# A change to a kernel

A Trainium2 kernel in raw Bass. Each change is traced through the code before it is run; then its result is given, and at the end why.

## The inputs

From the reference program:

~~~python
D_MODEL = 1024
BATCH = 1
SEQ = 256
DEPTH = 1
N_MEM = 256
SC_WIDTH = D_MODEL
SC_KERNEL = 3
CF_WIDTH = D_MODEL
CF_KERNEL = 31
XA_HEADS = 4
XA_HEAD_DIM = D_MODEL // XA_HEADS
PEER_HEADS = 8
PEER_NKEYS = 128
PEER_TOPK = 16
PEER_QDIM = 256
PEER_HALF = PEER_QDIM // 2
PEER_EXPERTS = PEER_NKEYS * PEER_NKEYS
PEER_CHUNK = 128
IN_COLS = 3 * SC_WIDTH + 2 * CF_WIDTH + 2 * D_MODEL
EPS = 1e-6
N_HEADS_A = 8
N_KV_A = 2
HEAD_DIM_A = 64
WINDOW = 128
BLOCK = 128
N_HEADS_B = 8
QK_NOPE = 64
QK_ROPE = 32
V_DIM_B = 64
Q_LORA = 256
KV_LORA = 128
ROPE_THETA = 10000.0
D_FF = 4 * D_MODEL
WIDTH_A = N_HEADS_A * HEAD_DIM_A
WIDTH_B = N_HEADS_B * V_DIM_B
KV_WIDTH_A = N_KV_A * HEAD_DIM_A
Q_HEAD_B = QK_NOPE + QK_ROPE
KV_HEAD_B = QK_NOPE + V_DIM_B
SPLITS = (D_MODEL, D_MODEL, WIDTH_A, KV_WIDTH_A, KV_WIDTH_A, Q_LORA, KV_LORA, QK_ROPE)
D_IN = int(sum(SPLITS))
SPLIT_IDX = tuple(int(i) for i in np.cumsum(SPLITS)[:-1])
_drawn_inputs = setup_inputs
def setup_inputs(seed=0):
    out = dict(first_inputs(seed))
    for name, value in second_inputs(seed + 1).items():
        if name != "x":
            out[name + "_2"] = value
    return out
def setup_inputs(seed=0):
    import zlib
    import numpy as np
    out = dict(_drawn_inputs(seed))
    spreads = {}
    factors = {'cf_b_pw1': 2.769,
     'cf_ln_g': 2.745,
     'cf_ln_b': 2.704,
     'norm_xa_g': 5.932,
     'norm_mem_g': 4.809,
     'q_a_norm_2': 7.439,
     'kv_a_norm_2': 4.657,
     'post_norm_mix_2': 3.743,
     'pre_norm_mlp_2': 12.825,
     'post_norm_mlp_2': 16.539,
     'sinks_2': 5.993}
    for name, (base, spread) in spreads.items():
        noise = np.random.default_rng([zlib.crc32(name.encode()), seed]).standard_normal(out[name].shape)
        drawn = base * np.exp(spread * noise) if base else spread * noise
        out[name] = __import__('jax').numpy.asarray(drawn.astype(out[name].dtype))
    for name, factor in factors.items():
        out[name] = (out[name] * factor).astype(out[name].dtype)
    return out
~~~

## The kernel

This version passes the check below. Parts that the changes do not touch are left out, as marked.

~~~python
from contextlib import ExitStack
import concourse.bass as bass
from concourse import mybir
F32, F32R, BF16 = mybir.dt.float32, mybir.dt.float32r, mybir.dt.bfloat16
I32, U32 = mybir.dt.int32, mybir.dt.uint32
ALU = mybir.AluOpType
ACT = mybir.ActivationFunctionType
AX = mybir.AxisListType.X
P = 128
SEQ = 256
D = 1024
DT = D // P
NC = SEQ // P
# ... lines 14 to 16 left out
PH, NKEYS, TOPK = 8, 128, 16
HA, HDA, KVA = 8, 64, 2
HB, NOPE, ROPE = 8, 64, 32
QHB, KVHB = NOPE + ROPE, 128
FF = 4096
RING, SLOT = 3, 2048
LEAD = 2
PAIRS = PH // 2
SEEN = 3 * P
ROWS_EARLY, ROWS_LATE = 5, 11
GROUP = 4
DIAGS = 8
LAST_GROUPS = ((0, 4), (4, 8), (8, 12), (12, 14), (14, 15), (15, 16))
FH = FF // P // 2
# ... lines 31 to 54 left out
def gate_tile(t):
    return ("ga", "gb")[t // DT], t % DT
def plan():
    p, split = [], {}
    def add(weight, blocks, name, per, engine, first=0):
        for n, b in enumerate(blocks):
            p.append((weight, b, [(name, first + n * per + j) for j in range(per)], engine))
    def other(name, n, engine, first=0):
        p.append((None, 0, [(name, first + i) for i in range(n)], engine))
    for b in range(4):
        add("w_in", [16 + b], "g", 2, "act", 2 * b)
        add("w_in", [12 + b], "a", 2, "dve", 2 * b)
    for b in range(4):
        add("w_in", [4 + b], "c", 2, "act", 2 * b)
        add("w_in", [8 + b], "x", 2, "dve", 2 * b)
        add("w_in", [b], "b", 2, "dve", 2 * b)
    add("w_in", range(20, 24), "gsc", 2, "act")
    add("w_in", range(24, 28), "gcf", 2, "act")
# ... lines 73 to 80 left out
    for pair in range(PAIRS):
        add("w_peer_q", [2 * pair, 2 * pair + 1], "pq", 2, "act", 4 * pair)
# ... lines 83 to 85 left out
    p.append(("w_in_2_tail", 0, [("ckv", 0), ("kr", 0)], "act"))
    add("w_in_2", [11], "cq", 2, "act")
    other("kv_square", 1, "act")
    p.append(("w_in_2", 10, [("ka", 0), ("va", 0), ("va", 1)], "act"))
# ... lines 90 to 93 left out
    for i in range(HA + HB + 3):
# ... lines 95 to 98 left out
        elif i == 1:
            p.append(("w_kv_b_2", 0, [("kn", h) for h in range(HB)], "act"))
        elif i == 2:
            other("vb", 4, "act")
        elif i == 3:
            other("krot", 1, "dve")
            p.append(("w_q_b_2", 0, [("qb", h) for h in range(HB // 2)], "act"))
        elif i == 4:
            other("qb", HB // 2, "act", HB // 2)
        elif i in ROTATED:
            other("qrot", 2, "dve", ROTATED[i])
        for t in GATE_TILES.get(i, ()):
            if t % 2 == 0:
                split[gate_tile(t + 1)] = "w_in_2", t // 2
                p.append(("w_in_2", t // 2, [gate_tile(t)], "act"))
            else:
                p.append((None, 0, [gate_tile(t)], "act"))
# ... lines 116 to 118 left out
    for half in range(2):
        add("w_up_2", range(8 * half, 8 * half + 8), "up", 2, "dve", FH * half)
        add("w_down_2", range(half, 16, 2), "down", 1, ("act", "dve")[half], 8 * half)
    return p, split
PLAN, SECOND_OF = plan()
LOADS = [(weight, b) for weight, b, _, _ in PLAN if weight]
LOAD_AT = {key: i for i, key in enumerate(LOADS)}
TILES = [(name, i, engine) for _, _, tiles, engine in PLAN for name, i in tiles]
TILE_AT = {(name, i): t for t, (name, i, _) in enumerate(TILES)}
LOAD_OF = {tile: LOAD_AT[weight, b] for weight, b, tiles, _ in PLAN if weight for tile in tiles}
LOAD_OF.update((tile, LOAD_AT[key]) for tile, key in SECOND_OF.items())
LAST_TILE = [max(TILE_AT[tile] for tile in LOAD_OF if LOAD_OF[tile] == i) for i in range(len(LOADS))]
FREE_ORDER = []
_seen = {"act": 0, "dve": 0}
for _, _, _e in TILES:
    _seen[_e] += 1
    FREE_ORDER.append((_e, _seen[_e]))
BEFORE_GATHERS = LOAD_OF["pq", 15]
DVE_BUSY = ([("w_in", b) for b in (*range(12), *range(20, 28))]
# ... lines 138 to 147 stand in the diff
    WHOLE_USE[_i] = 1 + sum(WHOLE_SLOT[_j] == _at for _j in WHOLE[:_n])
    OCCUPANT[_at] = _i
def slots_of(i):
    first = (i - (BEFORE_GATHERS - RING + 1)) % RING
    return i % RING, RING + 2 * first, RING + 2 * first + 1
LO_BY, HI_COUNT, RAW_COUNT = [], [], []
_seen = {"dve": 0, "pool": 0}
for _i in range(len(LOADS)):
    HI_COUNT.append(_i + 1 - sum(_j <= _i for _j in WHOLE))
    RAW_COUNT.append(sum(_j % RING == _i % RING and _j not in WHOLE for _j in range(_i + 1)))
    if _i in WHOLE:
        LO_BY.append(None)
        continue
    _e = "pool" if _i % 3 == 2 and _i not in BY_DVE or LOADS[_i] in DVE_BUSY else "dve"
    _seen[_e] += 1
    LO_BY.append((_e, _seen[_e]))
NORMS = [("mix", 8), ("mem", 8), ("ln_mean", 8), ("ln_var", 8), ("xa", 8), ("peer", 8), ("post_mix", 8), ("mlp", 8), ("post_mlp", 8)]
SQUARES = [(name, k) for name, k in NORMS if name != "ln_mean"]
ROOTS = [name for name, _ in NORMS if name != "ln_mean"]
NORM_AT = {name: i for i, (name, _) in enumerate(NORMS)}
NORMED = {}
_n = 0
for _name, _k in NORMS:
    if _name not in ("ln_mean", "xa", "mlp"):
        _n += _k
        NORMED[_name] = _n
SPLITS = {"h1": (8, 0, 0, None), "mem": (8, 1, 0, None), "sc": (8, 0, 0, ("gcf", 7)), "pw": (8, 1, 0, ("k", 7)),
          "merge": (8, 0, 0, ("sc", 7)), "xa": (8, 1, 0, ("pw", 7)), "o": (8, 0, 0, ("mix", 7)),
          "peer": (8, 1, 0, ("q", 7)), "oa": (4, 1, 0, ("qb", 7)), "ob": (4, 1, 4, ("qb", 7)),
          "wo": (8, 0, 0, ("gb", 7)), "mlp": (8, 1, 0, ("ob", 7)), "hid0": (FH, 2, 0, None),
          "hid1": (FH, 2, 0, ("down", 7))}
# ... lines 179 to 183 left out
SCALED = ("xa", "mlp")
# ... lines 185 to 191 left out
def two_blocks(nc, T):
    ctx = ExitStack()
    with ctx:
        def sem(name):
            return ctx.enter_context(nc.semaphore(name))
        def sb(name, words, dt=F32):
            return ctx.enter_context(nc.sbuf_tensor(name, [P, words], dt))
# ... lines 199 to 212 left out
        eps = sb("eps", 1)
# ... lines 214 to 229 left out
        sink_e = sb("sink_e", 2 * NC)
        row_all = sb("row_all", 2 * NC)
        row_inv = sb("row_inv", 2 * NC)
        def shared(*tensors):
            with ExitStack() as scope:
                return [scope.enter_context(nc.sbuf_tensor(name, [P, words], dt)) for name, words, dt in tensors]
        K2 = 2 * TOPK
        (rows_late,) = shared(("rows_late", ROWS_LATE * 2 * D, F32))
        raw = sb("raw", RING * SLOT)
        w_hi = sb("w_hi", RING * SLOT, F32R)
        w_lo = sb("w_lo", RING * SLOT, F32R)
        x_hi_b, x_lo_b = sb("x_hi_b", W, F32R), sb("x_lo_b", W, F32R)
        (rows_early, scores, q_peer, cand, top_v, top_i, top_f, fin_v, fin_i, part_i, part_f, pick, expert, gates,
         gsum, stage, pre, gel, weight) = shared(
            ("rows_early", ROWS_EARLY * 2 * D, F32), ("scores", NC * PAIRS * 4 * NKEYS, F32), ("q_peer", 8 * SEQ, F32),
            ("cand", 4 * NKEYS, F32), ("top_v", 2 * K2, F32), ("top_i", 2 * K2, U32), ("top_f", 2 * K2, F32),
# ... lines 246 to 251 stand in the diff
            ("sig", W, F32),
            ("cf_in", DT * CFW, F32),
            ("cx_in", DT * CXW, F32),
            ("c_buf", W, F32),
            ("cf_acc", W, F32), ("gate_sc", W, F32), ("gate_cf", W, F32))
        k_mem, v_mem, q_x, o_x, mem_raw = cf_in[:, 0:W], cx_in[:, 0:NC * D], c_buf, sig, cf_acc
        h_tok = squares
        square_gains, diag = h_norm[:, 0:D], h_norm[:, D:D + DIAGS * P]
# ... lines 260 to 266 left out
        def h_piece(c, k):
            return squares[:, c * D + k * P:c * D + (k + 1) * P]
# ... lines 269 to 272 left out
        late_places = list(range(RING))
        for load in range(BEFORE_GATHERS - RING + 1, BEFORE_GATHERS + 1):
            late_places += [RING + load % RING, 2 * RING + load % RING]
        late_places += [3 * RING, 3 * RING + 1]
        def expert_rows(k):
            if k < ROWS_EARLY:
                return rows_early[:, k * 2 * D:(k + 1) * 2 * D]
            at = late_places[k - ROWS_EARLY]
            return rows_late[:, at * 2 * D:(at + 1) * 2 * D]
        (gate_a, gate_b, q_a, k_a, v_a, c_q, c_kv, k_r, q_b, k_b, v_b, o_a, alibi) = shared(
            ("gate_a", W, F32), ("gate_b", W, F32), ("q_a", 4 * SEQ, F32), ("k_a", KVA * SEQ, F32),
            ("v_a", NC * P, F32), ("c_q", 2 * SEQ, F32), ("c_kv", SEQ, F32), ("k_r", SEQ, F32),
            ("q_b", HB * SEQ, F32), ("k_b", HB * SEQ, F32), ("v_b", NC * D, F32), ("o_a", 4 * SEQ, F32),
# ... lines 286 to 289 left out
        SEEN_BY = (slice(0, P), slice(P, SEEN))
        o_b = q_a
        (hid_hi, hid_lo, hid) = shared(("hid_hi", FH * SEQ, F32R), ("hid_lo", FH * SEQ, F32R), ("hid", 4 * SEQ, F32))
        x_hi.append(hid_hi)
        x_lo.append(hid_lo)
        psum = [ctx.enter_context(nc.psum_tensor(f"bank{i}", [P, 512], F32)) for i in range(8)]
        ACC = psum[0:4]
        STAT, SCORE, TRANS = psum[4], psum[5:7], (psum[7], psum[4])
        Y_ACC = [psum[5:7], (psum[4], psum[7])]
        H_STAT, X_STAT = psum[5], psum[6]
# ... lines 300 to 304 left out
        def k_of(name, lo=0, hi=None):
            at = CONST_AT[name]
            n = dict(CONSTS)[name]
            return const[:, at + lo:at + (n if hi is None else hi)]
# ... lines 309 to 313 left out
        raw_landed = [sem(f"raw_landed{i}") for i in range(RING)]
        whole_landed = [sem(f"whole_landed{i}") for i in range(SLOTS)]
# ... lines 316 to 328 left out
        acc_ready = sem("acc_ready")
# ... lines 330 to 362 left out
        rows_free = sem("rows_free")
# ... lines 364 to 386 left out
        def wait_tile(eng, name, i):
            eng.wait_ge(acc_ready, TILE_AT[name, i] + 1)
        def ring(buf, i):
            words = T[LOADS[i][0]].shape[2]
            return buf[:, (i % RING) * SLOT:(i % RING) * SLOT + words]
        def wait_halves_free(eng, i):
            if i >= RING and i - RING not in WHOLE:
                eng.wait_ge(acc_ready, LAST_TILE[i - RING] + 1)
            elif i - RING in WHOLE:
                eng.wait_ge(acc_ready, max(LAST_TILE[OCCUPANT[at]] for at in slots_of(i)[1:]) + 1)
        def w_lo_split(eng, api, i):
            eng.wait_ge(w_hi_ready, HI_COUNT[i])
            wait_halves_free(eng, i)
# ... lines 400 to 407 stand in the diff
            sp.dma_start(x_res[:].rearrange("p (t s) -> p t s", t=DT),
                         T["x_t"].rearrange("(t p) s -> p t s", p=P)).then_inc(x_landed, 16)
            def load(i):
                name, b = LOADS[i]
                if i >= RING and i - RING not in WHOLE:
                    engine, n = LO_BY[i - RING]
                    sp.wait_ge(w_lo_ready[engine], n)
                elif i - RING in WHOLE:
                    sp.wait_ge(acc_ready, LAST_TILE[OCCUPANT[i % RING]] + 1)
                sp.dma_start(ring(raw, i), T[name][b]).then_inc(raw_landed[i % RING], 16)
# ... lines 418 to 427 stand in the diff
            load(1)
            sp.dma_start(const[:], T["consts"]).then_inc(const_landed, 16)
            sp.dma_start(mem_raw.rearrange("p (t s) -> p t s", t=DT),
                         T["mem_t"].rearrange("(t p) s -> p t s", p=P)).then_inc(mem_landed, 16)
            sp.dma_start(pos_i, T["positions_2"].to_broadcast([P, SEQ])).then_inc(pos_landed, 16)
            sp.dma_start(pos_ci[:], T["positions_col"]).then_inc(pos_landed, 16)
            sp.dma_start(subkeys[:].rearrange("p (a n) -> p a n", a=2), T["subkeys_t"].rearrange("a c n -> c a n")).then_inc(subkeys_landed, 16)
            for i in range(2, BEFORE_GATHERS + 1):
                load(i)
            for i in WHOLE:
                load_whole(i)
            for i in range(WHOLE.stop, len(LOADS)):
                load(i)
            for half in range(2):
                tiles = slice(half * DT // 2, (half + 1) * DT // 2)
                sp.wait_ge(residual_added, DT + tiles.stop)
                sp.dma_start(T["out_t"].rearrange("(t p) s -> p t s", p=P)[:, tiles],
                             x_res[:].rearrange("p (t s) -> p t s", t=DT)[:, tiles]).then_inc(out_stored, 16)
            sp.wait_ge(out_stored, 32)
        @block.gpsimd
        def _(pool):
            g = nc.gpsimd
            g.memset(mean_d[:], 1.0 / D).then_inc(filled, 1)
# ... lines 451 to 456 left out
            g.memset(eps[:], EPS).then_inc(filled, 1)
            n_lo = [0]
            def subtract_to(last):
                while n_lo[0] <= min(last, len(LOADS) - 1):
                    if n_lo[0] not in WHOLE and LO_BY[n_lo[0]][0] == "pool":
# ... lines 462 to 464 left out
            def gathers(head, stage_at, first=False):
# ... lines 466 to 468 left out
                for k in range(TOPK):
                    if first:
                        if k == ROWS_EARLY:
                            for load in range(BEFORE_GATHERS - RING + 1, BEFORE_GATHERS + 1):
                                engine, n = LO_BY[load]
                                pool.wait_ge(w_lo_ready[engine], n)
                        elif k >= ROWS_EARLY + RING and (k - ROWS_EARLY - RING) % 2 == 0:
                            step = min((k - ROWS_EARLY - RING) // 2, RING - 1)
                            pool.wait_ge(acc_ready, LAST_TILE[BEFORE_GATHERS - RING + 1 + step] + 1)
                    else:
                        pool.wait_ge(rows_free, head * TOPK + (k + 1 - TOPK + DIAGS))
                        pool.sem_inc(slot_seen, 1)
                    g.indirect_dma_start(out=expert_rows(k), out_offset=None, in_=T["peer_uv"],
# ... lines 482 to 498 left out
            subtract_to(len(LOADS))
        @block.tensor
        def _(pe):
            tile = [0]
            def open_tile(name, i):
                t = tile[0]
                assert TILE_AT[name, i] == t, (name, i, t)
                if t >= 4:
                    engine, n = FREE_ORDER[t - 4]
                    pe.wait_ge(acc_freed[engine], n)
                tile[0] += 1
                return ACC[t % 4]
            def slot(name, b):
                i = LOAD_AT[name, b]
                engine, n = LO_BY[i]
                pe.wait_ge(w_lo_ready[engine], n)
                return ring(w_hi, i), ring(w_lo, i)
            def whole_slot(name, b):
                i = LOAD_AT[name, b]
                pe.wait_ge(whole_landed[WHOLE_SLOT[i]], 16 * WHOLE_USE[i])
                return whole(i)
            def linear_whole(name, which, wname, b, cols, lo=0, rows=P):
                w = whole_slot(wname, b)
                for j, i in enumerate(which):
                    out = open_tile(name, i)
                    for k in range(DT):
                        at = k * cols + lo + j * P
                        pe.wait_ge(h_ready, DT + k + 1)
                        mm = nc.tensor.matmul(by_chunk(out[0:rows, 0:SEQ]), w[:, at:at + rows], h_tile(k),
                                              start=(k == 0), stop=(k == DT - 1))
                    mm.then_inc(acc_ready, 1)
            def halves(x, k, cols=slice(0, SEQ)):
                _, pair, first, _ = SPLITS[x]
                pe.wait_ge(x_lo_ready, split_count(x, k))
                return ct(x_hi[pair], first + k)[:, cols], ct(x_lo[pair], first + k)[:, cols]
            def three(out, stationary, moving, first, last):
                (s_hi, s_lo), (m_hi, m_lo) = stationary, moving
                nc.tensor.matmul(out, s_hi, m_hi, start=first, stop=False)
                nc.tensor.matmul(out, s_hi, m_lo, start=False, stop=False)
                return nc.tensor.matmul(out, s_lo, m_hi, start=False, stop=last)
            def linear(name, which, wname, b, x, kt, cols, lo=0, rows=P, first_k=0, after=None):
                w = slot(wname, b)
                for j, i in enumerate(which):
                    out = open_tile(name, i)
                    for k in range(kt):
                        at = k * cols + lo + j * P
                        mm = three(out[0:rows, 0:SEQ], [half[:, at:at + rows] for half in w],
                                   halves(x, first_k + k), k == 0, k == kt - 1)
# ... lines 547 to 554 stand in the diff
                kt = NORMS[n][1]
                for k in range(kt) if only is None else only:
                    if k == 0 and n >= 1 and NORMS[n - 1][0] == "ln_mean":
                        pe.wait_ge(centred, DT)
                    elif k == 0 and n >= 1:
                        pe.wait_ge(rooted, ROOTS.index(NORMS[n - 1][0]) + 1)
                    ready(k)
                    mm = nc.tensor.matmul(STAT[:, 0:SEQ], ones[:], ct(src, k), start=(k == 0), stop=(k == kt - 1))
                    if k == kt - 1:
                        mm.then_inc(stat_ready, 1)
            def stat_sq(name, ones=mean_d, only=None):
                stat(name, lambda k: pe.wait_ge(squared, square_count(name, k)), squares, ones, only)
            def stat_after(name):
                def after(i):
                    if i >= 2:
                        stat_sq(name, only=[i - 2])
                    if i == DT - 1:
                        stat_sq(name, only=[i - 1, i])
                return after
            def attend_memory():
                for i in range(XH + 3):
                    if i < XH:
                        if i >= 2:
                            pe.wait_ge(s_exp, NC * (i - 1))
                        for c in range(NC):
                            for k in range(2):
                                mm = nc.tensor.matmul(ct(SCORE[i % 2], c), ct(q_x, 2 * i + k)[:, c * P:(c + 1) * P],
                                                      ct(k_mem, 2 * i + k), start=(k == 0), stop=(k == 1))
                        mm.then_inc(s_ready, 1)
                    if 2 <= i < XH + 2:
# ... lines 585 to 588 left out
                        for m in range(2):
                            for c in range(NC):
                                mm = nc.tensor.transpose(ct(TRANS[u % 2], m * NC + c, P),
                                                         ct(probs, u % 2, U2)[:, c * SEQ + m * P:c * SEQ + (m + 1) * P], ident)
                        mm.then_inc(pt_ready, 1)
                    if i >= 3:
                        u = i - 3
                        pe.wait_ge(pt_copied, u + 1)
                        out = open_tile("xpv", u)
                        for d in range(2):
                            for m in range(2):
                                at = m * D + u * XHD + d * P
                                mm = nc.tensor.matmul(ct(out, d), v_mem[:, at:at + P], ct(ct(probs_t, u % 2, U2), m),
                                                      start=(m == 0), stop=(m == 1))
                        mm.then_inc(acc_ready, 1)
            def scores(u):
# ... lines 605 to 614 left out
                for c in range(NC):
                    mm = nc.tensor.matmul(SCORE[u % 2][:, SEEN_BY[c]], q[:, c * P:(c + 1) * P], k[:, 0:(c + 1) * P],
                                          start=True, stop=True)
                mm.then_inc(s_ready, 1)
            def transpose_probs(u):
                pe.wait_ge(p_ready, u + 1)
                pe.wait_ge(pt_copied, u - 1)
                for n in range(3):
                    mm = nc.tensor.transpose(ct(TRANS[u % 2], n, P), ct(seen(probs, u), n, P), ident)
                mm.then_inc(pt_ready, 1)
            def sum_values(u):
# ... lines 626 to 628 left out
                out = open_tile(PV_TILES[kind], h)
                if kind == "a":
                    r = slice(HDA * (h % 2), HDA * (h % 2) + HDA)
                    values, row, at, width = v_a, P, (h // 4) * HDA, HDA
                else:
                    r = slice(NOPE * (h % 2), NOPE * (h % 2) + NOPE)
                    values, row, at, width = v_b, D, h * KVHB + NOPE, NOPE
                nc.tensor.matmul(out[r, 0:SEQ], values[:, at:at + width], pt[:, 0:SEQ], start=True, stop=False)
                nc.tensor.matmul(out[r, P:SEQ], values[:, row + at:row + at + width], pt[:, SEQ:SEEN],
                                 start=False, stop=True).then_inc(acc_ready, 1)
# ... lines 639 to 645 stand in the diff
            for b in range(4):
                for name, first in (("c", 4), ("x", 8), ("b", 0)):
                    linear(name, range(2 * b, 2 * b + 2), "w_in", first + b, "h1", DT, 256)
            for name, first in (("gsc", 20), ("gcf", 24)):
                for b in range(4):
                    linear(name, range(2 * b, 2 * b + 2), "w_in", first + b, "h1", DT, 256)
            for b in range(4):
                w = slot("w_kv", 4 + b)
                for c in range(NC):
                    out = open_tile("v", NC * b + c)
                    for k in range(DT):
                        mm = three(out[:, 0:256], halves("mem", k, slice(c * P, (c + 1) * P)),
                                   [half[:, k * 256:(k + 1) * 256] for half in w], k == 0, k == DT - 1)
                    mm.then_inc(acc_ready, 1)
            layer("k", "w_kv", "mem")
            stat("ln_mean", lambda k: pe.wait_ge(cf_ready, k + 1), cf_acc)
            for b in range(4):
                linear("sc", range(2 * b, 2 * b + 2), "sc_w_out", b, "sc", DT, 256)
                if b == 1:
                    stat_sq("ln_var")
            layer("pw", "cf_w_pw2", "pw")
            layer("mix", "w_mix_out", "merge", after=stat_after("xa"))
            layer("q", "w_q", "xa")
            wait_drained(pe, "q", 7)
            pe.wait_ge(const_landed, 16)
            attend_memory()
# ... lines 672 to 678 stand in the diff
                for c in range(NC):
                    out = open_tile("score", NC * pair + c)
                    for j in range(4):
                        mm = nc.tensor.matmul(out[:, j * P:(j + 1) * P], ct(q_peer, (4 * pair + j) % 8)[:, c * P:(c + 1) * P],
                                              subkeys[:, (j % 2) * NKEYS:(j % 2 + 1) * NKEYS], start=True, stop=True)
                    mm.then_inc(acc_ready, 1)
                for n in range(4 if pair == 0 else 0):
                    c, half = divmod(n, 2)
                    out = open_tile("htok", n)
                    for j in range(4):
                        mm = nc.tensor.transpose(out[:, j * P:(j + 1) * P],
                                                 ct(h_norm, 4 * half + j)[:, c * P:(c + 1) * P], ident)
                    mm.then_inc(acc_ready, 1)
            def bracket(c, start):
                for half in range(2):
                    mm = nc.tensor.matmul(Y_ACC[c][half][:, :], zeros[:], const[:, 0:512],
                                          start=start, stop=not start)
                return mm
            def add_rows(c, j, last=False):
                for k in range(TOPK):
                    pe.wait_ge(diag_ready, j * TOPK + (k + 1))
                    for t in range(DT):
                        mm = nc.tensor.matmul(ct(Y_ACC[c][t // 4], t % 4, P),
                                              expert_rows(k)[:, D + t * P:D + (t + 1) * P], ct(diag, k % DIAGS, P),
                                              start=False, stop=last and k == TOPK - 1 and t % 4 == 3)
                        if last and k == TOPK - 1 and t == DT // 2 - 1:
                            mm.then_inc(y_ready, 1)
                    mm.then_inc(y_ready if last and k == TOPK - 1 else rows_free, 1)
            def x_stats(c):
                pe.wait_ge(gains_spread, DT)
                for k in range(DT):
                    pe.wait_ge(x_squared, 2 * c + 1 + k // 4)
                    mm = nc.tensor.matmul(H_STAT[:, 0:P], ct(square_gains, k, P), h_piece(c, k),
                                          start=(k == 0), stop=(k == DT - 1))
                mm.then_inc(x_stat, 1)
                for k in range(DT):
                    mm = nc.tensor.matmul(X_STAT[:, 0:P], mean_d[:], h_piece(c, k), start=(k == 0), stop=(k == DT - 1))
                mm.then_inc(x_stat, 1)
            pe.sem_inc(rows_free, DIAGS)
            bracket(0, True)
            with pe.Fori(0, PH) as j:
# ... lines 720 to 722 left out
            add_rows(1, PH)
            add_rows(1, PH + 1)
            x_stats(0)
            with pe.Fori(PH + 2, 2 * PH - 1) as j:
                add_rows(1, j)
            add_rows(1, 2 * PH - 1, last=True)
# ... lines 729 to 731 left out
            def lora_stat(name, kt, ones, first):
                out = open_tile(name, 0)
                for k in range(kt):
                    pe.wait_ge(lora_squared, first + k + 1)
                    mm = nc.tensor.matmul(out[:, 0:SEQ], ones[:], ct(lora_squares, first + k),
                                          start=(k == 0), stop=(k == kt - 1))
                mm.then_inc(acc_ready, 1)
            def latent_keys():
                w = whole_slot("w_kv_b_2", 0)
                pe.wait_ge(lora_normed, 1)
                for h in range(HB):
                    out = open_tile("kn", h)
                    nc.tensor.matmul(out[0:NOPE, 0:SEQ], w[:, h * KVHB:h * KVHB + NOPE], c_kv[:],
                                     start=True, stop=True).then_inc(acc_ready, 1)
            def latent_values():
                w = whole_slot("w_kv_b_2", 0)
                for c in range(NC):
                    for part in range(2):
                        out = open_tile("vb", 2 * c + part)
                        nc.tensor.matmul(out[:, :], c_kv[:, c * P:(c + 1) * P], w[:, part * 512:(part + 1) * 512],
                                         start=True, stop=True).then_inc(acc_ready, 1)
            def latent_queries(heads):
                w = whole_slot("w_q_b_2", 0)
                for h in heads:
                    out = open_tile("qb", h)
                    for k in range(2):
                        pe.wait_ge(lora_normed, 2 + k)
                        at = k * HB * QHB + h * QHB
                        mm = nc.tensor.matmul(out[0:QHB, 0:SEQ], w[:, at:at + QHB], ct(c_q, k),
                                              start=(k == 0), stop=(k == 1))
                    mm.then_inc(acc_ready, 1)
            def beside_attention(i):
                if i == 0:
                    linear_whole("qa", range(2, 4), "w_in_2", 9, 256)
                elif i == 1:
                    latent_keys()
                elif i == 2:
                    latent_values()
                elif i == 3:
                    wait_drained(pe, "kr", 0)
                    out = open_tile("krot", 0)
                    nc.tensor.matmul(out[0:QHB, 0:SEQ], rot, k_r[NOPE:QHB, :], start=True, stop=True).then_inc(acc_ready, 1)
                    latent_queries(range(HB // 2))
                elif i == 4:
                    latent_queries(range(HB // 2, HB))
                elif i in ROTATED:
                    for h in (ROTATED[i], ROTATED[i] + 1):
                        out = open_tile("qrot", h)
                        wait_drained(pe, "qb", h)
                        nc.tensor.matmul(out[0:QHB, 0:SEQ], rot, ct(q_b, h)[NOPE:QHB, :],
                                         start=True, stop=True).then_inc(acc_ready, 1)
                for t in GATE_TILES.get(i, ()):
                    name, n = gate_tile(t)
                    linear_whole(name, [n], "w_in_2", t // 2, 256, lo=(t % 2) * P)
            linear_whole("ckv", range(1), "w_in_2_tail", 0, P + ROPE)
            linear_whole("kr", range(1), "w_in_2_tail", 0, P + ROPE, lo=P, rows=ROPE)
# ... lines 788 to 791 left out
            for c in range(NC):
                out = open_tile("va", c)
                for k in range(DT):
                    mm = nc.tensor.matmul(out[:, 0:P], h_piece(c, k), w[:, k * 256 + P:(k + 1) * 256],
                                          start=(k == 0), stop=(k == DT - 1))
                mm.then_inc(acc_ready, 1)
            lora_stat("q_square", 2, mean_q, 1)
            linear_whole("qa", range(2), "w_in_2", 8, 256)
            for i in range(HA + HB + 3):
                u = XH + i
                if i < HA + HB:
                    if i == 0:
                        wait_drained(pe, "qa", 0)
                    elif i == 2:
                        wait_drained(pe, "qa", 1)
                    elif i == 4:
                        wait_drained(pe, "qa", 3)
                    elif i >= HA:
# ... lines 810 to 812 left out
                    scores(u)
                if 2 <= i < HA + HB + 2:
                    transpose_probs(u - 2)
                if i >= 3:
                    sum_values(u - 3)
                beside_attention(i)
            for name, wname in (("oa", "w_o_a_2"), ("ob", "w_o_b_2")):
                for b in range(2):
                    linear(name, range(4 * b, 4 * b + 4), wname, b, name, 4, 512)
# ... lines 822 to 830 stand in the diff
            assert tile[0] == len(TILES)
        @block.scalar
        def _(act):
            s = nc.scalar
            def square(name, ready, src):
                for k in range(dict(NORMS)[name]):
                    square_tile(name, k, ready, src)
            def square_tile(name, k, ready, src):
# ... lines 839 to 842 left out
            def split_hi(x, k, ready, src, **scale):
                _, pair, first, reader = SPLITS[x]
                if reader is not None and k == 0:
                    act.wait_ge(acc_ready, TILE_AT[reader] + 1)
# ... lines 847 to 852 left out
            def ahead(name, i):
                if (name, i) in LOAD_OF:
                    at = LOAD_OF[name, i]
                    if at not in WHOLE:
                        round_to(min(at + LEAD, BEFORE_GATHERS) if at <= BEFORE_GATHERS else at + LEAD)
            def round_to(last):
                while n_hi[0] <= min(last, len(LOADS) - 1):
                    i = n_hi[0]
                    n_hi[0] += 1
                    if i in WHOLE:
                        continue
                    act.wait_ge(raw_landed[i % RING], 16 * RAW_COUNT[i])
                    wait_halves_free(act, i)
                    s.activation(ring(w_hi, i), ring(raw, i), ACT.Copy).then_inc(w_hi_ready, 1)
            def normed_tile(norm_name):
                first = NORMED[norm_name] - dict(NORMS)[norm_name]
# ... lines 869 to 871 left out
            def root(name):
                act.wait_ge(stat_ready, NORM_AT[name] + 1)
                n = ROOTS.index(name)
                if n:
                    if ROOTS[n - 1] in SCALED:
                        wait_drained(act, {"xa": "q", "mlp": "up"}[ROOTS[n - 1]], 0)
                    else:
                        act.wait_ge(normed, NORMED[ROOTS[n - 1]])
                s.activation(root_buf[:], STAT[:, 0:SEQ], ACT.Sqrt, bias=eps[:, 0:1]).then_inc(rooted, 1)
            def drain(name, i, out, func=ACT.Copy, width=SEQ, bias=None, rows=slice(0, P)):
                ahead(name, i)
                wait_tile(act, name, i)
                more = {} if bias is None else {"bias": bias}
# ... lines 885 to 901 left out
            def exponents(u):
                kind, h = UNITS[u]
                act.wait_ge(s_front, u + 1)
                for c in range(NC):
# ... lines 906 to 909 left out
                    if kind == "a":
                        s.activation(sink_e[:, at:at + 1], v("sinks_2", h), ACT.Exp,
# ... lines 912 to 930 left out
            split_all("h1", normed_tile("mix"), h_norm)
            round_to(1)
            for b in range(4):
# ... lines 934 to 939 left out
                elif b == 1:
                    root("mem")
                elif b == 2:
# ... lines 943 to 955 left out
            for b in range(4):
                for c in range(NC):
                    i = NC * b + c
                    drain("v", i, v_mem[:, c * D + b * 256:c * D + (b + 1) * 256], width=256)
# ... lines 960 to 964 left out
            for b in range(2):
                ahead("sc", 2 * b)
            root("ln_var")
            for i in range(8):
                normed_tile("ln_var")(i)
                s.activation(ct(cf_acc, i), ct(sig, i), ACT.Sigmoid, bias=v("cf_ln_b", i)).then_inc(ln_sig, 1)
                if i % 2:
                    split_hi("pw", i - 1, lambda k: act.wait_ge(ln_out, k + 1), ct(sig, i - 1))
# ... lines 973 to 978 stand in the diff
                split_hi("merge", i, lambda k: act.wait_ge(merged, k + 1), ct(gate_sc, i))
            for i in range(8):
                ahead("mix", i)
                square_tile("xa", i, drained_tile("mix"), x_res)
                split_hi("xa", i, lambda k: None, ct(x_res, i), scale=v("norm_xa_g", i))
            root("xa")
            for i in range(8):
# ... lines 986 to 991 stand in the diff
            root("peer")
            split_all("peer", normed_tile("peer"), h_norm)
            def exp_gates(p):
                act.wait_ge(gates_in, p + 1)
                at = gates[:, bass.ds(p * K2, K2)]
                s.activation(at, at, ACT.Exp).then_inc(gates_exp, 1)
            for pair in range(PAIRS):
                for i in range(4 * pair, 4 * pair + 4):
                    drain("pq", i, ct(q_peer, i % 8))
# ... lines 1001 to 1006 left out
            def head(g_, side, groups=None):
                for q, (lo, hi) in enumerate(groups or [(at, at + GROUP) for at in range(0, TOPK, GROUP)]):
                    act.wait_ge(dotted, g_ * TOPK + hi)
                    s.activation(gel[:, lo:hi], pre[:, side * TOPK + lo:side * TOPK + hi], ACT.Gelu).then_inc(gelu_done, 1)
                    act.wait_ge(weight_ready, g_ * (TOPK // GROUP) + (q + 1))
                    for k in range(lo, hi):
                        act.wait_ge(rows_free, g_ * TOPK + (k + 1))
                        s.activation(ct(diag, k % DIAGS, P), ident, ACT.Copy,
                                     scale=weight[:, side * TOPK + k:side * TOPK + k + 1]).then_inc(diag_ready, 1)
            def square_x(c):
                for half in range(2):
                    act.wait_ge(y_added, 2 * c + half + 1)
                    s.activation(squares[:, c * D + half * 512:c * D + (half + 1) * 512].rearrange("p (t s) -> p t s", t=4),
                                 x_half(c, half), ACT.Square).then_inc(x_squared, 1)
            def root_of_h(c):
# ... lines 1022 to 1024 left out
                s.activation(pos_row[:, 0:P], H_STAT[:, 0:P], ACT.Sqrt, bias=eps_squared[:, 0:1]).then_inc(x_rooted, 1)
            def root_of_x(c):
                act.wait_ge(x_stat, 2 * c + 2)
                s.activation(pos_row[:, P:2 * P], X_STAT[:, 0:P], ACT.Sqrt, bias=eps[:, 0:1]).then_inc(x_rooted, 1)
# ... lines 1029 to 1032 left out
            head(PH, 0)
            exp_gates(PAIRS + 1)
            square_x(0)
            head(PH + 1, 1)
# ... lines 1037 to 1042 left out
            head(NC * PH - 2, 0)
            head(NC * PH - 1, 1, LAST_GROUPS)
            s.activation(sink_e[:, 0:1], eps[:, 0:1], ACT.Sqrt)
# ... lines 1046 to 1051 left out
            def root_of_lora(name):
                wait_tile(act, name, 0)
                s.activation(root_buf[:], acc(name, 0), ACT.Sqrt, bias=eps[:, 0:1]).then_inc(acc_freed["act"], 1)
# ... lines 1055 to 1075 left out
            def beside_attention(i):
# ... lines 1077 to 1079 left out
                elif i == 1:
# ... lines 1081 to 1083 left out
                elif i == 2:
                    for c in range(NC):
                        for half in range(2):
                            drain("vb", 2 * c + half, v_b[:, c * D + half * 512:c * D + (half + 1) * 512], width=512)
                elif i in (3, 4):
# ... lines 1089 to 1100 left out
                if i == 15:
                    round_to(LOAD_OF["oa", 0])
                elif i == 18:
# ... lines 1104 to 1109 left out
                    normalise(u - 1)
                if 2 <= i < HA + HB + 2:
                    copy_transposed(u - 2)
                beside_attention(i)
            split_all("ob", drained_tile("bpv", lambda k: 2 * k + 1), o_b)
            for name, gate in (("ga", gate_a), ("gb", gate_b)):
                wait_drained(act, name, DT - 1)
                for half in range(2):
# ... lines 1118 to 1123 stand in the diff
                ahead("ob", i)
                split_hi("wo", i, lambda k: act.wait_ge(merged, DT + k + 1), ct(gate_a, i))
            for i in range(8):
                drain("wo", i, ct(h_norm, i))
                square_tile("post_mix", i, drained_tile("wo"), h_norm)
            root("post_mix")
            for i in range(DT):
                split_hi("mlp", i, lambda k: act.wait_ge(residual_added, k + 1), ct(x_res, i),
                         scale=v("pre_norm_mlp_2", i))
                square_tile("mlp", i, lambda k: None, x_res)
            root("mlp")
            for half in range(2):
                for i in range(FH):
                    ahead("up", FH * half + i)
                    split_hi(f"hid{half}", i, lambda k: act.wait_ge(hid_ready, FH * half + k + 1), ct(hid, i % 4))
# ... lines 1139 to 1146 left out
        def _(dve):
            w_ = nc.vector
            def link(ins, s=None):
                dve.wait_ge(*done(ins, dve_step if s is None else s))
            def rstd_of(name, to=None):
                dve.wait_ge(rooted, ROOTS.index(name) + 1)
                link(w_.reciprocal(rstd[:] if to is None else to, root_buf[:]))
            def norm(name, src, gain, dst, by=None):
                rstd_of(name, by)
                for i in range(NORMS[NORM_AT[name]][1]):
                    tok = done(w_.scalar_tensor_tensor(out=ct(dst, i), in0=ct(src, i), scalar=v(gain, i),
                                                       in1=rstd[:] if by is None else by,
                                                       op0=ALU.mult, op1=ALU.mult), normed)
                dve.wait_ge(*tok)
            def split_lo(x, k, src, gain=None):
                _, pair, first, reader = SPLITS[x]
                if reader is not None and k == 0:
                    dve.wait_ge(acc_ready, TILE_AT[reader] + 1)
                dve.wait_ge(x_hi_ready, split_count(x, k))
                out, hi = ct(x_lo[pair], first + k), ct(x_hi[pair], first + k).bitcast(F32)
                if gain is None:
# ... lines 1168 to 1185 left out
            def ahead(name, i):
                if (name, i) in LOAD_OF:
                    at = LOAD_OF[name, i]
                    if at not in WHOLE:
                        subtract_to(min(at + LEAD, BEFORE_GATHERS) if at <= BEFORE_GATHERS else at + LEAD)
            def subtract_to(last):
                while n_lo[0] <= min(last, len(LOADS) - 1):
                    if n_lo[0] not in WHOLE and LO_BY[n_lo[0]][0] == "dve":
# ... lines 1194 to 1199 left out
            norm_split("mix", x_res, "norm_mix_g", h_norm, "h1")
# ... lines 1201 to 1224 left out
            for i in range(8):
# ... lines 1226 to 1233 left out
                elif i == 5:
                    split_all("mem", mem_raw)
                elif i == 6:
# ... lines 1237 to 1296 left out
            def gate_short(which):
                for i in which:
# ... lines 1299 to 1325 left out
            def residual(name, scaled_for=None):
                for i in range(8):
# ... lines 1328 to 1330 left out
                    if scaled_for is not None and i:
                        split_lo(scaled_for[0], i - 1, ct(x_res, i - 1), scaled_for[1])
                dve.wait_ge(*token)
                if scaled_for is not None:
# ... lines 1335 to 1382 left out
            def inverse_sums(u):
# ... lines 1384 to 1387 left out
                if kind == "a":
                    dve.wait_ge(s_sink, NC * (u - XH + 1))
                    link(w_.tensor_tensor(row_all[:, both], row_sum[:, both], sink_e[:, both], ALU.add))
# ... lines 1391 to 1402 left out
            norm_split("peer", x_res, "norm_peer_g", h_norm, "peer")
            def top16(rows, step):
# ... lines 1405 to 1410 left out
                for call in calls:
                    for n, row in enumerate(rows):
                        if last[n] is not None:
# ... lines 1414 to 1429 left out
            def choose(p):
# ... lines 1431 to 1463 left out
                if not choose_links:
                    choose_links.append(made[0])
# ... lines 1466 to 1478 left out
            for i in range(0, 8, 2):
                ahead("pq", i)
# ... lines 1481 to 1483 left out
            for i in range(8, 16, 2):
                ahead("pq", i)
            wait_drained(dve, "htok", 3)
            def products(g_, c, side, pieces=(), last=False):
                pieces = iter(pieces)
                def weigh(q, lo, hi):
                    dve.wait_ge(gelu_done, g_ * (TOPK // GROUP) + (q + 1))
                    w_.tensor_tensor(weight[:, side * TOPK + lo:side * TOPK + hi], gel[:, lo:hi],
                                     gates[:, bass.ds(g_ * TOPK + lo, hi - lo)], ALU.mult).then_inc(weight_ready, 1)
                for k in range(TOPK):
                    dve.wait_ge(rows_landed[k], g_ * 16 + 16)
                    row = expert_rows(k)[:, 0:D]
                    w_.scalar_tensor_tensor(out=row, in0=row, scalar=1.0, in1=h_tok[:, c * D:(c + 1) * D],
                                            op0=ALU.mult, op1=ALU.mult,
                                            accum_out=pre[:, side * TOPK + k:side * TOPK + k + 1]).then_inc(dotted, 1)
                    if last:
                        for q, (lo, hi) in enumerate(LAST_GROUPS):
                            if k == hi - 1:
                                weigh(q, lo, hi)
# ... lines 1503 to 1517 left out
            def spread_gains():
# ... lines 1519 to 1521 left out
                link(w_.tensor_scalar(gain_square[:], gain_square[:], EPS, 1.0 / D, ALU.add, ALU.mult))
# ... lines 1523 to 1638 left out
            for half in range(2):
                x = f"hid{half}"
                for i in range(FH):
# ... lines 1642 to 1644 left out
                    wait_tile(dve, "up", FH * half + i)
                    if i >= 4:
                        dve.wait_ge(x_lo_ready, split_count(x, i - 4))
                    elif half:
                        dve.wait_ge(x_lo_ready, split_count("hid0", FH - 1))
                    dve.wait_ge(*freed(w_.scalar_tensor_tensor(out=turns[:], in0=acc("up", FH * half + i), scalar=0.0,
# ... lines 1651 to 1677 left out
    half = ROPE // 2
# ... lines 1679 to 1686 left out
def kernel(**inputs):
# ... lines 1688 to 1719 left out
    T = {name: nc.dram_tensor(name + "_dram", x.shape, mybir.dt.from_np(x.dtype), kind="ExternalInput").ap()
         for name, x in arrays.items()}
    T["out_t"] = nc.dram_tensor("out_dram", (D, SEQ), F32, kind="ExternalOutput").ap()
# ... lines 1723 to 1725 left out
~~~

## The check

Each version is built for the chip and then run in the instruction-level simulator with its race detector on. The run must end, and the outputs must be finite and agree with the reference within bounds. A version can fail by a data race, a semaphore race, a deadlock, NaN or inf, wrong values, a read of memory that it has not written, or a refusal by the build. The simulator fills memory that was never written with NaN and refuses most reads of bytes that still belong to an earlier tile. The race detector takes semaphore waits and drains, with what follows from them, as order. Queue order serves between TensorE's matmuls and transposes, except in the row-tile case below; on another engine it does not order a compute instruction's write after an earlier compute instruction's read, whatever the distance. It also counts as data races, when nothing orders them, two engines on one PSUM bank and 32-partition quadrant, reads included; two matmuls from different row tiles of one tiling mode into one bank and quadrant; and two Pool instructions in which different Q7 cores both read or both write the same 16 partitions, the cores being counted from each operand's start partition. A wait on an engine's compute instruction covers its earlier compute instructions. Most reads of SBUF or PSUM bytes last written under another tensor's name are refused, padding included.

## Change 1, to the kernel above

~~~diff
--- before.py
+++ after.py
@@ -138,10 +138,10 @@
             + [("w_kv", b) for b in range(4, 8)] + [("cf_w_pw2", b) for b in range(2)]
             + [("w_peer_q", b) for b in range(2, 6)]
             )
-BY_DVE = range(LOAD_OF["pq", 12], LOAD_OF["gb", 7])
+BY_DVE = range(LOAD_OF["pq", 12], LOAD_OF["up", 6])
 WHOLE = range(BEFORE_GATHERS + 1, LOAD_OF["gb", 7] + 1)
-SLOTS = 9
-WHOLE_SLOT = dict(zip(WHOLE, [*range(SLOTS), 0, 1, 2, 7, 8, 6]))
+SLOTS = 11
+WHOLE_SLOT = dict(zip(WHOLE, [*range(SLOTS - 2), 0, 1, 2, 9, 10, 8]))
 OCCUPANT, WHOLE_USE = {}, {}
 for _n, _i in enumerate(WHOLE):
     _at = WHOLE_SLOT[_i]
@@ -246,6 +246,7 @@
             ("fin_v", K2, F32), ("fin_i", K2, U32), ("part_i", K2, U32), ("part_f", K2, F32), ("pick", 2 * K2, F32),
             ("expert", NC * P, U32), ("gates", NC * P, F32), ("gsum", 4, F32), ("stage", 2 * TOPK, U32),
             ("pre", 2 * TOPK, F32), ("gel", TOPK, F32), ("weight", 2 * TOPK, F32))
+        (spare,) = shared(("spare", 2 * SLOT, F32))
         x_hi = [sb("x_hi_a", W, F32R), x_hi_b]
         x_lo = [sb("x_lo_a", W, F32R), x_lo_b]
         (sig, cf_in, cx_in, c_buf, cf_acc, gate_sc, gate_cf) = shared(
@@ -400,8 +401,10 @@
             api.tensor_tensor(ring(w_lo, i), ring(raw, i), ring(w_hi, i).bitcast(F32),
                               ALU.subtract).then_inc(w_lo_ready[LO_BY[i][0]], 1)
         def whole(i):
-            at = late_places[WHOLE_SLOT[i]] * 2 * D
-            return rows_late[:, at:at + T[LOADS[i][0]].shape[2]]
+            at, words = WHOLE_SLOT[i], T[LOADS[i][0]].shape[2]
+            if at >= SLOTS - 2:
+                return spare[:, (at - SLOTS + 2) * SLOT:(at - SLOTS + 2) * SLOT + words]
+            return rows_late[:, late_places[at] * 2 * D:late_places[at] * 2 * D + words]
         block = ctx.enter_context(nc.Block())
         @block.sync
         def _(sp):
@@ -418,10 +421,10 @@
             def load_whole(i):
                 name, b = LOADS[i]
                 n, at = i - WHOLE[0], WHOLE_SLOT[i]
-                if n < SLOTS:
-                    sp.wait_ge(rows_free, NC * PH * TOPK - TOPK + DIAGS + ROWS_EARLY + max(n + 1, RING))
+                if WHOLE_USE[i] > 1:
+                    sp.wait_ge(acc_ready, LAST_TILE[WHOLE[at]] + 1)
                 else:
-                    sp.wait_ge(acc_ready, LAST_TILE[WHOLE[at]] + 1)
+                    sp.wait_ge(rows_free, NC * PH * TOPK - TOPK + DIAGS + ROWS_EARLY + min(max(n + 1, RING), SLOTS - 2))
                 sp.dma_start(whole(i), T[name][b]).then_inc(whole_landed[at], 16)
             sp.dma_start(vec[:], T["vecs"]).then_inc(vec_landed, 16)
             load(0)
@@ -547,8 +550,25 @@
                     mm.then_inc(acc_ready, 1)
                     if after is not None:
                         after(i)
+            def linear_wide(name, which, wname, b, x, beside=lambda k: None):
+                outs = []
+                for j, i in enumerate(which):
+                    w = slot(wname, b + j // 2)
+                    outs.append((open_tile(name, i), w, j % 2 * P))
+                for k in range(DT):
+                    moving = halves(x, k)
+                    for out, w, lo in outs:
+                        at = k * 256 + lo
+                        mm = three(out[:, 0:SEQ], [half[:, at:at + P] for half in w], moving, k == 0, k == DT - 1)
+                        if k == DT - 1:
+                            mm.then_inc(acc_ready, 1)
+                    beside(k)
             def layer(name, wname, x, after=None):
-                for b in range(4):
+                linear_wide(name, range(2), wname, 0, x)
+                if after is not None:
+                    for i in range(2):
+                        after(i)
+                for b in range(1, 4):
                     linear(name, range(2 * b, 2 * b + 2), wname, b, x, DT, 256, after=after)
             def stat(name, ready, src=squares, ones=mean_d, only=None):
                 n = NORM_AT[name]
@@ -639,7 +659,10 @@
             pe.wait_ge(filled, 6)
             stat_sq("mix")
             for b in range(4):
-                linear("g", range(2 * b, 2 * b + 2), "w_in", 16 + b, "h1", DT, 256)
+                if b == 0:
+                    linear_wide("g", range(2), "w_in", 16, "h1")
+                else:
+                    linear("g", range(2 * b, 2 * b + 2), "w_in", 16 + b, "h1", DT, 256)
                 linear("a", range(2 * b, 2 * b + 2), "w_in", 12 + b, "h1", DT, 256)
                 if b == 1:
                     stat_sq("mem")
@@ -672,7 +695,10 @@
             layer("xo", "w_xo", "o", after=stat_after("peer"))
             for pair in range(PAIRS):
                 for b in (2 * pair, 2 * pair + 1):
-                    linear("pq", range(2 * b, 2 * b + 2), "w_peer_q", b, "peer", DT, 256)
+                    if b == 0:
+                        linear_wide("pq", range(2), "w_peer_q", 0, "peer")
+                    else:
+                        linear("pq", range(2 * b, 2 * b + 2), "w_peer_q", b, "peer", DT, 256)
                 if pair == 0:
                     pe.wait_ge(subkeys_landed, 16)
                 wait_drained(pe, "pq", 4 * pair + 3)
@@ -822,9 +848,12 @@
             layer("wo", "w_out_2", "wo", after=stat_after("post_mix"))
             for half in range(2):
                 for b in range(8):
-                    if (half, b) == (0, 1):
-                        stat_sq("mlp")
-                    linear("up", range(FH * half + 2 * b, FH * half + 2 * b + 2), "w_up_2", 8 * half + b, "mlp", DT, 256)
+                    if (half, b) == (0, 0):
+                        linear_wide("up", range(3), "w_up_2", 0, "mlp", beside=lambda k: stat_sq("mlp", only=[k]))
+                    elif (half, b) == (0, 1):
+                        linear("up", [3], "w_up_2", 1, "mlp", DT, 256, lo=P)
+                    else:
+                        linear("up", range(FH * half + 2 * b, FH * half + 2 * b + 2), "w_up_2", 8 * half + b, "mlp", DT, 256)
                 for b in range(8):
                     linear("down", [8 * half + b], "w_down_2", 2 * b + half, f"hid{half}", FH, P,
                            after=None if half == 0 else lambda i: stat_after("post_mlp")(i - 8))
@@ -973,6 +1002,7 @@
                     split_hi("pw", i, lambda k: act.wait_ge(ln_out, k + 1), ct(sig, i))
                 if i == 3:
                     ahead("sc", 4)
+            s.activation(sink_e[:, 0:1], eps[:, 0:1], ACT.Sqrt)
             ahead("sc", 6)
             for i in range(8):
                 ahead("pw", i)
@@ -986,6 +1016,7 @@
                 ahead("q", i)
             softmax_memory()
             split_all("o", drained_tile("xpv", lambda k: k // 2), o_x)
+            s.activation(sink_e[:, 0:1], eps[:, 0:1], ACT.Sqrt)
             for i in range(8):
                 ahead("xo", i)
                 square_tile("peer", i, drained_tile("xo"), x_res)
@@ -1118,6 +1149,7 @@
                     at = ct(gate, half, 4 * SEQ)
                     s.activation(at, at, ACT.Sigmoid).then_inc(gates_open, 1)
                     ahead("oa", 4)
+            s.activation(sink_e[:, 0:1], eps[:, 0:1], ACT.Sqrt)
             for i in range(8):
                 ahead("oa", i)
             for i in range(8):
~~~

### Trace

1. Hunks in order.
 - `BY_DVE` now ends at `LOAD_OF["up", 6]`: more `LO_BY` entries become "dve" (`w_lo_ready` counts).
 - `SLOTS` 9 to 11, with a new `WHOLE_SLOT` list: `whole_landed`, `OCCUPANT`, `WHOLE_USE`.
 - `spare`: a scoped name of 2*SLOT F32 words.
 - `whole(i)`: slots 9 and 10 go to `spare`.
 - `load_whole`: the branch tests `WHOLE_USE`; the `rows_free` target is clamped.
 - `linear_wide`, used by `layer`, by "g" block 0, by "pq" block 0 and by "up" tiles 0 to 2 (ACC banks, `acc_ready`; STAT through `beside`).
 - Three ACT Sqrt writes to `sink_e[:, 0:1]`.

2. Slot list. `WHOLE` has 15 entries, since the old list had 9 + 6. New slots by n: 0..8 to 0..8, then 9→0, 10→1, 11→2, 12→9, 13→10, 14→8. `WHOLE_USE` is 2 for n = 9, 10, 11, 14 and 1 elsewhere. A second use waits for `LAST_TILE[WHOLE[at]]`: for n = 14 that is `WHOLE[8]`, the first occupant of slot 8; for n = 9 it is `WHOLE[0]`. Both are the right occupant. `whole_slot` waits 16 on slots 9 and 10, and 32 on slot 8's second use. Counts agree.

3. Where does `spare` lie? `shared` releases its scope, so names after it reuse the bytes. `rows_late` is 11*2048*4 = 90112 bytes, equal to raw, w_hi and w_lo (3*24576) plus x_hi_b and x_lo_b (2*8192). The `rows_early` group starts next and is released. `spare` (16384 bytes) starts there, and so do `x_hi_a` and `x_lo_a` (8192 each, as W is DT*SEQ = 2048). `spare` therefore covers exactly rows 0 and 1 of `rows_early` and the pair-0 halves. The later `sig` and `gate_a` groups begin after it. No space grows.

4. May n = 12 and 13 be loaded while rows 0 and 1 are in use? The target is 256-16+8+5+min(13, 9) = 262. `rows_free` gets 8 from `sem_inc` plus 255, the last row going to `y_ready`: 263 at most, so 262 is reachable. It means 254 rows done, the last head's k = 0..13. Rows 0 and 1 are read before that, and their DVE in-place products precede `diag_ready`. n = 8 also needs 5+9, k up to 13, which is `late_places[8]`. Without the clamp n = 12 would ask 266 and never pass; the clamp prevents this.

5. Who next writes those bytes? Pair 0 is used by "h1", "sc", "merge", "o" and then "wo", whose `SPLITS` reader is ("gb", 7). Both `split_hi` and `split_lo` wait `acc_ready` at that tile, the last tile of n = 14, later than those of n = 12 and 13. "oa" and "ob" use pair 1. The spare weights are written and read under the name `spare`, 2048 words each. Closed.

6. Ring reuse after `WHOLE`. `load` takes `OCCUPANT[0..2]` = n 9, 10, 11. `wait_halves_free` takes slot pairs (3,4), (5,6), (7,8) with occupants n 3,4 / 5,6 / 7,14. For the first load after `WHOLE`, i-(BEFORE_GATHERS-2) is 18, so `first` is 0. The third load (ob, first block) now waits for gb 7; earlier the second did. ACT rounds in order and already waited for gb 7 at the second, so ACT meets nothing stricter. On DVE the third load's wait moves from gate 5/6 tiles to gb 7. Could DVE stop there while PE needs DVE to reach gb 7? Printed DVE frees in attention are rotations; the placing of DVE's `ahead("oa", ...)` is left out. Nothing printed makes a cycle; this stays a small open risk.

7. `BY_DVE` to up 6 means up loads 0 to 2 as well. DVE subtracts in order and `LO_BY` is recounted for both engines, so PE and SP wait on the right counts. `ahead("up", 0)` reaches up load 2, whose rounding ACT does at its own `ahead("up", 0)` after `root("mlp")`. That needs the mlp statistics, hence DVE's residual and `split_lo`. The up loop follows the residual in DVE's stream, so no cycle is seen.

8. `linear_wide` arithmetic. For j = 0, 1 `lo` is 0, 128; for j = 2 the block is b+1 and `lo` 0. `at = k*256+lo` equals `linear`'s `k*cols+lo+j*P`. Each tile has its own bank `ACC[t % 4]`, so the interleaved start flags clear different banks; the Trainium skill's PSUM page confines such a clear to the bank written. At k = 7 the tiles increment in tile order, and PE completes matmuls in program order, so `wait_tile` holds.

9. Early opening. Tile up 2 is opened before up 0 finishes and needs t-4 = wo 6 freed, an ACT drain independent of "up". "pq" 1 needs xo 5, "k" 1 needs v 5, "xo" 1 needs xpv 1, all before the wide pair. At most three open tiles exist against four banks, so no open waits on the group's own tiles. In `layer` `after(0)` and `after(1)` do nothing, because `stat_after` acts from i = 2.

10. "up" specially. `slot("w_up_2", 1)` is asked before the first matmul, so up load 1's halves must exist before mlp statistics. ACT rounds it at `drain("wo", 6)`: wo's last load + LEAD 2 is up load 1, if "w_out_2" directly precedes "up" (the `add` lines are left out). DVE's matching `ahead("wo", ...)` is left out too, but the same lead reaches it. Free-halves needs wo load 2, done by then. `beside(k)` runs k = 0..7 once each: k = 0 waits `rooted` of post_mix, each waits `squared`, start at 0, stop and `stat_ready` at 7. ACT squares after `split_hi` with no wait on PE's up tiles. STAT is bank 4; ACC is 0 to 3. Up 3 follows with `lo=P`, so block 1 columns 128..255, and `LAST_TILE` of that block is still up 3. Block 0 is last read at up 1's k = 7, its own `LAST_TILE`.

11. Sqrt writes. Operands are legal: SBUF, [P,1], `eps` filled and already used by `root`. Does the third overwrite `sink_e` column 0 while DVE's `inverse_sums` reads it? That reader links `row_all` before the reciprocals, and ACT's `normalise` of each unit needs the inverse, in program order before the new write; its wait line is left out, but kind "a" ends eight units earlier and later units' handshakes cover it. The first two precede any read of `sink_e`; the memory softmax has no sinks in the printed lines. Repeated writes by ACT are separated by cross-engine waits. The values are finite and never read.

12. Weighing. No certain fault appears. The riskiest new access is the weight DMA into `spare` over rows 0/1 and pair 0; it is closed by the 262 wait and by the "wo" reader ("gb", 7). The residual risk is a cycle through hidden DVE `ahead` placement (steps 6, 10). Forecast: the version passes.

Verdict before the run: it passes the check (chance of passing: 82 in 100).

### Result

The version passed the check. It also gave the right result on a Trainium2 chip.

## Why change 1 passed

A near version deadlocked:

~~~text
DeadlockException: Deadlock detected!
simulate(): machine quiescent with 7 timeline(s) still parked — deadlock:
  The program has branches, so an instruction said to be still to come may never run.
  Core 0: SP is stuck at I-209 (DMACopy, kernel.py:428): rows_free (Sem178) is 263 and must be >= 264. Everything found on this core that adds to it has run; PE I-6167 (Matmult, kernel.py:727) is the last in program order.
  Core 0: PL is stuck at I-847 (EventSemaphore, just before kernel.py:401): w_hi_ready (Sem114) is 64 and must be >= 78. ACT I-11148 (Activation, kernel.py:895) would add 1, but comes 2 instructions after I-11145, where ACT is stuck; 39 more instructions would add to it.
[cut]
~~~

From that version to this one:

~~~diff
--- before.py
+++ after.py
@@ -425,5 +425,5 @@
                     sp.wait_ge(acc_ready, LAST_TILE[WHOLE[at]] + 1)
                 else:
-                    sp.wait_ge(rows_free, NC * PH * TOPK - TOPK + DIAGS + ROWS_EARLY + min(max(n + 1, RING), SLOTS))
+                    sp.wait_ge(rows_free, NC * PH * TOPK - TOPK + DIAGS + ROWS_EARLY + min(max(n + 1, RING), SLOTS - 2))
                 sp.dma_start(whole(i), T[name][b]).then_inc(whole_landed[at], 16)
             sp.dma_start(vec[:], T["vecs"]).then_inc(vec_landed, 16)
~~~

The easiest place to break is the first fill of the two added slots, n = 12 and n = 13, where `spare` lies over rows 0 and 1 of `rows_early`. The DMA must wait until the last head has used those rows, yet the count it asks for must be reachable.

From the code, `rows_free` starts with `pe.sem_inc(rows_free, DIAGS)`, 8. Each of the 256 rows adds one, except that the last row's final increment goes to `y_ready`: 8 + 255 = 263 at most. The base of the wait is 256 - 16 + 8 + 5 = 253. With `SLOTS - 2` the clamp is 9, so n = 12 asks 262. That means 254 rows done, the last head through k = 13, so rows 0 and 1 are finished.

With `min(..., SLOTS)` it asks 253 + 11 = 264. The message says exactly that: `rows_free` "is 263 and must be >= 264". SP then issues no further weight load, and the rest parks behind it; Pool's stop at `w_hi_ready` 64 of 78 is likely a consequence.

The earlier kernel had nine slots, so n = 8 already asked at most 262. The next writers of these bytes, the "wo" halves, wait for ("gb", 7) in `SPLITS`.

The trace in hindsight. Step 4 decided it. It found the 263 ceiling and the 262 request, and saw that an unclamped n = 12 "would ask 266" (253 + 13); the near version's looser clamp asks 264, also too much. 

Steps 6, 7, 10 and 11 leaned on left-out lines: DVE's `ahead` calls, the order of the plan around "w_out_2", and the wait inside `normalise`. The pass settles the doubt about a cycle in steps 6 and 10 for this build, and the race doubt over `sink_e` in step 11 as the checker sees it. The chip result was right as well.

To carry over. When slots are added to a buffer whose first fill waits on a count of finished rows, recompute the largest value that semaphore can reach, less any increment sent to another semaphore, and compare it with the wait of each new slot.
